# A change to a kernel

A Trainium2 kernel in raw Bass. Each change is traced through the code before it is run; then its result is given, and at the end why.

## The inputs

From the reference program:

~~~python
D_MODEL = 1024
BATCH = 1
SEQ = 256
DEPTH = 2
N_MEM = 256
N_EVEN = (DEPTH + 1) // 2
N_ODD = DEPTH // 2
EPS = 1e-6
ROPE_THETA = 10000.0
GLA_HEADS = 4
GLA_DK = D_MODEL // 16
GLA_DV = D_MODEL // 8
GLA_GATE_RANK = 16
GLA_TAU = 16.0
GLA_CHUNK = 64
SB_HEADS = 8
SB_DH = D_MODEL // 16
SB_Q_BLOCK = 128
MOBA_HEADS = 8
MOBA_DH = D_MODEL // 16
MOBA_BLOCK = 256
MOBA_TOPK = 3
MOBA_Q_BLOCK = 64
RG_WIDTH = D_MODEL // 2
RG_BLOCKS = 8
RG_BDIM = RG_WIDTH // RG_BLOCKS
RG_CONV = 4
RG_C = 8.0
XA_HEADS = 4
XA_DH = D_MODEL // 8
PEER_HEADS = 8
PEER_NKEYS = 128
PEER_N = PEER_NKEYS * PEER_NKEYS
PEER_DQ = D_MODEL // 4
PEER_TOPK = 16
PEER_T_BLOCK = 128
EVEN_WIDTHS = (GLA_HEADS * GLA_DK, GLA_HEADS * GLA_DK, GLA_HEADS * GLA_DV, GLA_HEADS * GLA_DV,
               GLA_GATE_RANK, SB_HEADS * SB_DH, SB_HEADS * SB_DH, SB_HEADS * SB_DH)
EVEN_IN = sum(EVEN_WIDTHS)
EVEN_OUT = GLA_HEADS * GLA_DV + SB_HEADS * SB_DH
ODD_IN = sum(ODD_WIDTHS)
~~~

The reference program's inputs, by name, type and shape:

~~~text
x: float32 [1, 256, 1024]
mem: float32 [1, 256, 1024]
positions: int32 [1, 256]
ev_norm: float32 [1, 1024]
ev_w_in: float32 [1, 1024, 3088]
ev_gla_gate_up: float32 [1, 16, 256]
ev_gla_gate_b: float32 [1, 256]
ev_gla_out_norm: float32 [1, 128]
ev_w_out: float32 [1, 1024, 1024]
od_norm: float32 [1, 1024]
od_w_in: float32 [1, 1024, 2560]
od_q_norm: float32 [1, 64]
od_k_norm: float32 [1, 64]
od_conv_w: float32 [1, 4, 512]
od_conv_b: float32 [1, 512]
od_gate_a_w: float32 [1, 8, 64, 64]
od_gate_a_b: float32 [1, 512]
od_gate_x_w: float32 [1, 8, 64, 64]
od_gate_x_b: float32 [1, 512]
od_lambda: float32 [1, 512]
od_w_out: float32 [1, 1024, 1024]
xa_norm: float32 [2, 1024]
xa_mem_norm: float32 [2, 1024]
xa_wq: float32 [2, 1024, 512]
xa_wkv: float32 [2, 1024, 1024]
xa_q_norm: float32 [2, 128]
xa_k_norm: float32 [2, 128]
xa_wo: float32 [2, 512, 1024]
ffn_norm: float32 [2, 1024]
peer_wq: float32 [2, 1024, 2048]
peer_subkeys: float32 [2, 8, 2, 128, 128]
peer_u: float32 [2, 16384, 1024]
peer_v: float32 [2, 16384, 1024]
~~~

## The kernel

This version passes the check below. Parts that the changes do not touch are left out, as marked.

~~~python
import math
from contextlib import ExitStack
import concourse.bass as bass
import numpy as np
from concourse import mybir
D = 1024
T = 256
M = 256
P = 128
KC = D // P
TT = T // P
LAYERS = 2
BANKS = 8
BANK = 512
EPS = 1e-6
EXP_LN_SET = 6
GLA_H, GLA_DK, GLA_DV, GLA_RANK, GLA_TAU = 4, 64, 128, 16, 16.0
GLA_CHUNK = 64
SB_H, SB_D = 8, 64
MO_H, MO_D = 8, 64
RG_W, RG_CONV, RG_C = 512, 4, 8.0
RG_B = 64
XA_H, XA_D = 4, 128
PE_H, PE_K, PE_KEYS, PE_DQ = 8, 16, 128, 128
EXPERTS = PE_KEYS * PE_KEYS
PAIRS = PE_H * PE_K
EV = dict(gq=0, gk=256, gv=512, gr=1024, gg=1536, sq=1552, sk=2064, sv=2576)
OD = dict(mq=0, mk=512, mv=1024, rx=1536, rg=2048)
RING = 4
BLOCK = 4096
VECS = {}
# ... lines 32 to 38 left out
NVEC = sum(n for _, n in VECS.values())
LEVELS = [P >> i for i in range(8)]
CONSTS = {}
# ... lines 42 to 45 left out
NCONST = sum(n for _, n in CONSTS.values())
G = 8
TURNS = T // G
RECTS = ((0, 1, 16, 0), (1, 3, 8, 16), (4, 4, 4, 40), (8, 8, 1, 56))
CANDS = 64
LATE_EXP = 4
LATE_FLIP = 6
LATE_IN = 8
def constants():
    c = np.zeros((P, NCONST), np.float32)
    def put(name, a):
        at, n = CONSTS[name]
        c[:, at:at + n] = np.asarray(a, np.float32).reshape(P, n)
# ... lines 59 to 76 left out
def picks():
    p, f = np.arange(3 * G)[:, None], np.arange(G * P)[None, :]
    return (p // 3 == f // P).astype(np.dtype("bfloat16"))
def weight_blocks(d):
    def cols(w, at, n=512):
        return w[:, at:at + n].rearrange("(k p) n -> p k n", p=P)
    out = []
    def memory(l):
        out.append((f"xk{l}", cols(d[f"xa_wkv{l}"], 0), f"xk{l}.1"))
        out.append((f"xv{l}", cols(d[f"xa_wkv{l}"], 512), f"xv{l}.1"))
    def rest(l):
        out.append((f"xq{l}", cols(d[f"xa_wq{l}"], 0), f"xq{l}.1"))
        out.append((f"xo{l}", cols(d[f"xa_wo{l}"], 0, 1024), f"xo{l}.3"))
        for b in range(4):
            out.append((f"pq{l}{b}", cols(d[f"peer_wq{l}"], 512 * b), f"pq{l}.{2 * b + 1}"))
        out.append((f"sub{l}", d["subkeys"][l], f"ps{l}.7"))
# ... lines 93 to 107 left out
    def attention(score, flip, mix, heads, per_mix):
        for h in range(heads + 2):
            if h < heads:
                jobs.append(f"{score}{h}")
            if 0 <= h - 1 < heads:
                jobs.append(f"{flip}{h - 1}")
            if h - 2 >= 0 and (h - 2) % per_mix == 0:
                jobs.append(f"{mix}{(h - 2) // per_mix}")
    def memory(l):
        jobs.extend([f"xk{l}.{i}" for i in range(2)] + [f"xkn{l}.{i}" for i in range(2)])
        jobs.extend(f"xv{l}.{i}" for i in range(2))
    def cross(l):
        jobs.append(f"norm_xa{l}")
        jobs.extend([f"xq{l}.{i}" for i in range(2)] + [f"xqn{l}.{i}" for i in range(2)])
        attention(f"xs{l}.", f"xt{l}.", f"xm{l}.", XA_H, 1)
        jobs.extend(f"xo{l}.{i}" for i in range(4))
    def peer(l):
        jobs.append(f"norm_ffn{l}")
        jobs.extend(f"pq{l}.{i}" for i in range(8))
        jobs.extend(f"xr{l}.{i}" for i in range(4))
        jobs.extend(f"ps{l}.{i}" for i in range(8))
        jobs.append(f"pt{l}")
# ... lines 130 to 152 left out
def trunk(nc, d, out_d):
    F, I32, U32, BF = mybir.dt.float32, mybir.dt.int32, mybir.dt.uint32, mybir.dt.bfloat16
    ACT, ALU, AX = mybir.ActivationFunctionType, mybir.AluOpType, mybir.AxisListType
    X = AX.X
    JOB = psum_jobs()
    BLOCKS = weight_blocks(d)
    AT = {name: b for b, (name, _, _) in enumerate(BLOCKS)}
    with ExitStack() as ctx:
        def sb(name, shape, dt=F):
            return ctx.enter_context(nc.sbuf_tensor(name, shape, dt))
        def sem(name):
            return ctx.enter_context(nc.semaphore(name))
# ... lines 165 to 180 left out
        vM = kv[:, 1024:2048].rearrange("p (m n) -> p m n", n=512)
        red = sb("red", [P, T])
        rstd = sb("rstd", [P, T])
        small = sb("small", [P, 256])
        idxT = sb("idxT", [P, T], U32)
# ... lines 186 to 193 left out
        def const(name):
            at, n = CONSTS[name]
            return cst[:, at:at + n]
        def vec(name):
            at, n = VECS[name]
            return vecs[:, at:at + n]
# ... lines 200 to 262 left out
        row_a, row_at, line = sqb[:, 1792:1920], sqb[:, 1920:2048], sqb[:, 1536:1664]
        i16 = rstd[:].bitcast(U32).rearrange("p (c k) -> p c k", k=PE_K)
        eidx, gates = red[:, 0:PAIRS], red[:, PAIRS:2 * PAIRS]
        slot = [arena[:, j * 2 * D:(j + 1) * 2 * D] for j in range(G)]
        x_parts = arena[:, 12288:15360].bitcast(BF).rearrange("p (t c d) -> p t c d", c=3, d=D)
# ... lines 268 to 270 left out
        psum = ctx.enter_context(nc.psum_tensor("psum", [P, BANKS, BANK], F))
# ... lines 272 to 279 left out
        act_chain, dve_chain = sem("act_chain"), sem("dve_chain")
# ... lines 281 to 335 left out
        block = ctx.enter_context(nc.Block())
        def full(eng, name):
            n = JOB[name]
            eng.wait_ge(psum_full[n % BANKS], n // BANKS + 1)
            return psum[:, n % BANKS, :]
        def bank_free(name):
            return psum_free[JOB[name] % BANKS]
        def copied(eng, *names):
            for name in names:
                n = JOB[name]
                eng.wait_ge(psum_free[n % BANKS], n // BANKS + 1)
        def parts(name, n):
            return [f"{name}{i}" for i in range(n)]
        def pairs(ap, n=T):
            return ap[:, 0:2 * n].rearrange("p (a t) -> p a t", t=n)
        NORM = {n: i + 1 for i, n in enumerate(["ev", "mem", "xa0", "ffn0", "od", "xa1", "ffn1"])}
        H = {n: i + 1 for i, n in enumerate(["ev", "xa0", "ffn0", "od", "xa1", "ffn1"])}
        HEAD = {"x0": 0, "m": XA_H, "x1": XA_H + MO_H}
        x_dram = nc.dram_tensor("x_parts", (LAYERS, T * 3, D), BF, kind="Internal").ap()
        def turns(engine, turn, stops=(), done=0):
            if done == 0:
                turn(0, 0)
            for stop, between in (*stops, (TURNS - 2, None)):
                with engine.Fori(done // 2, stop // 2) as n:
                    turn(2 * n + 1, 1)
                    turn(2 * n + 2, 0)
                if between:
                    between()
                done = stop
            turn(TURNS - 1, 1)
        @block.sync
        def _(sp):
# ... lines 368 to 373 left out
            def load(b):
                _, src, _ = BLOCKS[b]
                if b >= RING:
                    full(sp, BLOCKS[b - RING][2])
                dst = ring[:, b % RING, :]
                if len(src.shape) == 3:
                    dst = dst.rearrange("p (k n) -> p k n", n=src.shape[2])
                else:
                    dst = dst[:, 0:src.shape[1]]
                sp.dma_start(dst, src).then_inc(w_loaded[b % RING], 16)
# ... lines 384 to 401 left out
                def fetch(i, odd):
                    if not (isinstance(i, int) and i < 2):
                        sp.wait_ge(spread, G * i + (l * T - G))
                    sp.dma_start(row_turn[:, odd, :], x_dram[l, bass.ds(i * 3 * G, 3 * G), :]).then_inc(row_in[odd], 16)
# ... lines 406 to 410 left out
        def _(pe):
            seen = [0]
            def job(name):
                n = JOB[name]
                assert n == seen[0], (name, n, seen[0])
                seen[0] += 1
                if n >= BANKS:
                    pe.wait_ge(psum_free[n % BANKS], n // BANKS)
                return psum[:, n % BANKS, :], psum_full[n % BANKS]
            def weights(name, shape3=None):
                b = AT[name]
                pe.wait_ge(w_loaded[b % RING], 16 * (b // RING + 1))
                n = shape3 or 512
                return ring[:, b % RING, :].rearrange("p (k n) -> p k n", n=n)
            def mm(out, lhsT, rhs, start=True, stop=True):
                return nc.tensor.matmul(out, lhsT, rhs, start=start, stop=stop)
            def features(name, w, col, rhs, nk=KC):
                o, done = job(name)
                for j in range(2):
                    for k in range(nk):
                        last = mm(o[:, j * T:(j + 1) * T], w[:, k, col + j * P:col + (j + 1) * P],
                                  rhs[:, k, :], k == 0, k == nk - 1)
                last.then_inc(done, 1)
                return last
            def rows(name, w, lhs, tile):
                o, done = job(name)
                for k in range(KC):
                    last = mm(o, lhs[:, k, tile * P:(tile + 1) * P], w[:, k, :], k == 0, k == KC - 1)
                last.then_inc(done, 1)
            def norm(name):
                pe.wait_ge(summed, NORM[name])
                o, done = job(f"norm_{name}")
                mm(o[:, 0:T], ones, red[:]).then_inc(done, 1)
            def memory(l):
                pe.wait_ge(mem_ready, l + 1)
                w = weights(f"xk{l}")
                for i in range(2):
                    features(f"xk{l}.{i}", w, 2 * P * i, mh)
                for i in range(2):
                    pe.wait_ge(k_sq, 4 * l + i + 1)
                    o, done = job(f"xkn{l}.{i}")
                    mm(o, ones, sqb[:, i * 512:(i + 1) * 512]).then_inc(done, 1)
                w = weights(f"xv{l}")
                for i in range(2):
                    rows(f"xv{l}.{i}", w, mh, i)
            def attention(score, flip, mix, heads, per_mix):
                for h in range(heads + 2):
                    if h < heads:
                        score(h)
                    if 0 <= h - 1 < heads:
                        flip(h - 1)
                    if h - 2 >= 0:
                        mix(h - 2)
# ... lines 464 to 474 left out
                def score(h):
                    if h == 0:
                        pe.wait_ge(k_norm, 4 * l + 4)
                    o, done = job(f"xs{l}.{h}")
                    for q in range(TT):
                        last = mm(o[:, q * M:(q + 1) * M], xqT[:, h, q * P:(q + 1) * P], knT[:, h, :])
                    last.then_inc(done, 1)
                def flip(h):
                    pe.wait_ge(probs_norm, at + h + 1)
                    o, done = job(f"xt{l}.{h}")
                    for m in range(2):
                        for q in range(TT):
                            last = nc.tensor.transpose(o[:, m * T + q * P:m * T + (q + 1) * P],
                                                       xp[:, h % 2, q, m * P:(m + 1) * P], ident)
                    last.then_inc(done, 1)
                def mix(h):
                    copied(pe, f"xt{l}.{h}")
                    if h == 0:
                        copied(pe, f"xv{l}.0", f"xv{l}.1")
                    o, done = job(f"xm{l}.{h}")
                    for m in range(2):
                        last = mm(o[:, 0:T], vM[:, m, h * P:(h + 1) * P], xpt[:, h % 2, m, :], m == 0, m == 1)
                    last.then_inc(done, 1)
# ... lines 498 to 502 left out
            def project_out(kind):
                for b in range(2):
                    w = weights(f"{kind}_out{b}")
                    for i in range(2):
                        features(f"{kind}_out{2 * b + i}", w, 2 * P * i, mixT)
# ... lines 508 to 537 left out
                def spread_x(i, j, odd):
                    if j == 0:
                        pe.wait_ge(row_in[odd], 8 * (i + (turn_at + 2 - odd)))
                    if j >= 2 or not isinstance(i, int) or i:
                        pe.wait_ge(dotted, G * i + (at + j - 1))
                    for b in range(2):
                        last = mm(xb[j % 2][:, b * BANK:(b + 1) * BANK], pick[:, j * P:(j + 1) * P],
                                  row_turn[:, odd, b * BANK:(b + 1) * BANK])
                    last.then_inc(spread, 1)
                def turn_back(i):
                    pe.wait_ge(turn_out, i + (turn_at + 1))
                    pe.wait_ge(added, i + (turn_at + 1))
                    pe.sem_inc(turn_seen, 1)
                    for c in range(KC):
                        last = nc.tensor.transpose(po[:, c, :], y_turn[:, c * P:(c + 1) * P], ident[0:G, 0:G])
                    last.then_inc(turned, 1)
# ... lines 554 to 571 left out
                def flip_late():
                    pe.wait_ge(routed, 2 * l + 2)
                    nc.tensor.transpose(late_bank[:, 0:P], eidx, ident)
                    nc.tensor.transpose(late_bank[:, P:2 * P], gates, ident).then_inc(late_flipped, 1)
# ... lines 576 to 614 left out
                    q_, k_ = gqk[:, 0:2], gqk[:, 2:4]
                for par in range(2):
                    r = slice(64 * par, 64 * par + 64)
                    o, done = job(f"lev{li}.{par}")
                    for a in range(2):
                        if li == 0:
                            last = mm(o[:, a * P:(a + 1) * P], k_[r, a, 0:P], q_[r, a, P:T])
                        else:
                            for t in range(TT):
                                c = (2 * a + t) * P
                                last = mm(o[:, c:c + P], k_[r, a, t * P:(t + 1) * P], q_[r, a, t * P:(t + 1) * P])
                    last.then_inc(done, 1)
            pe.wait_ge(scores_in, 1)
            copied(pe, "gv0", "gv1")
            for i in range(2):
                o, done = job(f"glao{i}")
                for j in range(2):
                    h = 2 * i + j
                    a, par = h // 2, h % 2
                    v0, v1 = gv[:, 0, h * P:(h + 1) * P], gv[:, 1, h * P:(h + 1) * P]
                    mm(o[:, j * T:j * T + P], v0, attn[:, par, a, 0, :])
                    mm(o[:, j * T + P:(j + 1) * T], v0, cross01[:, par, a, :], True, False)
                    last = mm(o[:, j * T + P:(j + 1) * T], v1, attn[:, par, a, 1, :], False, True)
                last.then_inc(done, 1)
            for i in range(2):
                copied(pe, f"glao{i}")
                o, done = job(f"glan{i}")
                mm(o, ones, sqb[:, i * 512:(i + 1) * 512]).then_inc(done, 1)
            def sb_score(h):
                r, a = slice(64 * (h % 2), 64 * (h % 2) + 64), h // 2
                if h == 0:
                    copied(pe, "sq0", "sq1", "sk0", "sk1", "sv0", "sv1")
                o, done = job(f"sbz{h}")
                mm(o[:, 0:T], sqk[r, 4 + a, 0:P], sqk[r, a, :])
                mm(o[:, T:T + P], sqk[r, 4 + a, P:T], sqk[r, a, P:T]).then_inc(done, 1)
            def sb_flip(h):
                r, a = slice(64 * (h % 2), 64 * (h % 2) + 64), h // 2
                pe.wait_ge(sb_rem, h + 1)
                rem = sb_log[:, h % 3, :]
                o, done = job(f"sbr{h}")
                mm(o[:, 0:T], const("tri"), rem[:, 0:T], True, False)
                mm(o[:, P:T], ones, rem[:, T:T + P], False, False)
                mm(o[:, 0:T], sqk[r, 4 + a, 0:P], sqk[r, a, :], False, True)
                mm(o[:, T:T + P], const("tri"), rem[:, T:T + P], True, False)
                mm(o[:, T:T + P], sqk[r, 4 + a, P:T], sqk[r, a, P:T], False, True).then_inc(done, 1)
            mix_bank = {}
            def mix64(jobname, h, v, wt):
                if h % 2 == 0:
                    mix_bank["o"] = job(f"{jobname}{h // 2}")
                o, done = mix_bank["o"]
                r = slice(64 * (h % 2), 64 * (h % 2) + 64)
                mm(o[r, 0:T], v[:, 0, h * 64:(h + 1) * 64], wt[:, 0:T], True, False)
                last = mm(o[r, P:T], v[:, 1, h * 64:(h + 1) * 64], wt[:, T:T + P], False, True)
                return last, done
            def sb_mix(h):
                pe.wait_ge(sb_wt, h + 1)
                last, done = mix64("sbo", h, sv, sb_w[:, h % 3, :])
                if h % 2:
                    last.then_inc(done, 1)
                else:
                    last.then_inc(sb_mixed, 1)
            attention(sb_score, sb_flip, sb_mix, SB_H, 2)
            memory(0)
            pe.wait_ge(gla_out, 1)
            copied(pe, *parts("sbo", 4))
            project_out("ev")
            cross(0)
            peer(0)
            norm("od")
            pe.wait_ge(h_ready, H["od"])
            for b, n in enumerate(("mq", "mk")):
                w = weights(f"od_{n}")
                features(f"mqk{2 * b}", w, 0, hT)
                features(f"mqk{2 * b + 1}", w, 256, hT)
            for i in range(4):
                pe.wait_ge(mo_sq, i + 1)
                o, done = job(f"mqkn{i}")
                mm(o, head_ones, sqb[:, i * 512:(i + 1) * 512]).then_inc(done, 1)
            w = weights("od_mv")
            rows("mv0", w, hT, 0)
            rows("mv1", w, hT, 1)
            for n in ("rx", "rg"):
                w = weights(f"od_{n}")
                features(f"{n}0", w, 0, hT)
                features(f"{n}1", w, 256, hT)
            for i in range(4):
                pe.wait_ge(qk_in, i + 1)
                o, done = job(f"rot{i}")
                mm(o, const("rot"), mqk[:, 2 * i:2 * i + 2, :].rearrange("p a t -> p (a t)")).then_inc(done, 1)
            for c in range(4):
                pe.wait_ge(conv_ready, c + 1)
                o, done = job(f"rgate{c}")
                mm(o[:, 0:T], w_rg[:, 0, c, :], xcT[:, c, :])
                mm(o[:, T:2 * T], w_rg[:, 1, c, :], xcT[:, c, :]).then_inc(done, 1)
            def mo_score(h):
                if h == 0:
                    pe.wait_ge(rot_in, 4)
                    copied(pe, "mv0", "mv1")
                r, a = slice(64 * (h % 2), 64 * (h % 2) + 64), h // 2
                o, done = job(f"ms{h}")
                mm(o[:, 0:P], mqkr[r, a, 0:P], mqkr[r, 4 + a, 0:P])
                mm(o[:, P:3 * P], mqkr[r, a, P:T], mqkr[r, 4 + a, :]).then_inc(done, 1)
            def mo_flip(h):
                pe.wait_ge(probs_norm, HEAD["m"] + h + 1)
                o, done = job(f"mt{h}")
                for i in range(3):
                    last = nc.tensor.transpose(o[:, i * P:(i + 1) * P], mp[:, h % 2, i * P:(i + 1) * P], ident)
                last.then_inc(done, 1)
            def mo_mix(h):
                copied(pe, f"mt{h}")
                last, done = mix64("mm", h, mv, mpt[:, h % 2, :])
                if h % 2:
                    last.then_inc(done, 1)
                else:
                    last.then_inc(mo_mixed, 1)
            attention(mo_score, mo_flip, mo_mix, MO_H, 2)
            memory(1)
            pe.wait_ge(mix_dve, 1)
            copied(pe, *parts("mm", 4))
            project_out("od")
            cross(1)
            peer(1)
            assert seen[0] == len(JOB)
        @block.scalar
        def _(act):
            count = [0]
            def link(ins):
                count[0] += 1
                ins.then_inc(act_chain, 1)
                act.wait_ge(act_chain, count[0])
            def fn(out, in_, f, **k):
                return nc.scalar.activation(out, in_, f, **k)
            def exp_and_ln():
                nc.scalar.add_instruction(mybir.InstLoadActFuncSet(
                    name=nc.get_next_instruction_name(), engine=mybir.EngineType.Activation,
                    act_func_set_id=EXP_LN_SET, ins=[], outs=[]))
            def copy_out(name, dst, scale=1.0):
                width = 1
                for n in dst.shape[1:]:
                    width *= n
                o = full(act, name)[0:dst.shape[0], 0:width]
                if len(dst.shape) == 3:
                    o = o.rearrange("p (a t) -> p a t", t=dst.shape[2])
                fn(dst, o, ACT.Copy, scale=scale).then_inc(bank_free(name), 1)
            def square(name, src):
                if NORM[name] > 1:
                    act.wait_ge(summed, NORM[name] - 1)
                fn(sqb[:], src, ACT.Square).then_inc(squared, 1)
            def norm(name):
                o = full(act, f"norm_{name}")
                fn(rstd[:], o[:, 0:T], ACT.Ln, scale=1.0 / D, bias=EPS).then_inc(bank_free(f"norm_{name}"), 1)
                copied(act, f"norm_{name}")
                fn(rstd[:], rstd[:], ACT.Exp, scale=-0.5).then_inc(rstd_ready, 1)
            def project(names, dsts, scales=None):
                for i, (n, x) in enumerate(zip(names, dsts)):
                    copy_out(n, x, (scales or [1.0] * len(names))[i])
            def head_norms(l, kind, src):
                copied(act, f"{kind}{l}.0", f"{kind}{l}.1")
                for i in range(2):
                    fn(sqb[:, i * 512:(i + 1) * 512], src[:, 2 * i:2 * i + 2, :].rearrange("p a t -> p (a t)"),
                       ACT.Square).then_inc(k_sq, 1)
                for i in range(2):
                    o = full(act, f"{kind}n{l}.{i}")
                    r = sqb[:, 1024 + i * 512:1024 + (i + 1) * 512]
                    fn(r, o, ACT.Ln, scale=1.0 / XA_D, bias=EPS).then_inc(bank_free(f"{kind}n{l}.{i}"), 1)
                    copied(act, f"{kind}n{l}.{i}")
                    fn(r, r, ACT.Exp, scale=-0.5).then_inc(k_rstd, 1)
            def memory(l):
                project([f"xk{l}.0", f"xk{l}.1"], [knT[:, 0:2, :], knT[:, 2:4, :]])
                head_norms(l, "xk", knT)
                project([f"xv{l}.0", f"xv{l}.1"], [vM[:, 0, :], vM[:, 1, :]])
            def cross(l):
                copied(act, *parts("ev_out" if l == 0 else "od_out", 4))
                square(f"xa{l}", xT[:].rearrange("p c t -> p (c t)"))
                norm(f"xa{l}")
                project([f"xq{l}.0", f"xq{l}.1"], [xqT[:, 0:2, :], xqT[:, 2:4, :]])
                head_norms(l, "xq", xqT)
                at = HEAD[f"x{l}"]
                def probs_of(h):
                    act.wait_ge(neg_max, at + h + 1)
                    o = full(act, f"xs{l}.{h}")
                    for q in range(TT):
                        ins = fn(xp[:, h % 2, q, :], o[:, q * M:(q + 1) * M], ACT.Exp, scale=XA_D ** -0.5,
                                 bias=small[:, 4 * (h % 2) + q:4 * (h % 2) + q + 1],
                                 accum_out=small[:, 4 * (h % 2) + 2 + q:4 * (h % 2) + 3 + q])
                        if q == 0:
                            link(ins)
                    ins.then_inc(bank_free(f"xs{l}.{h}"), 1)
                for h in range(XA_H + 2):
                    if h < XA_H:
                        probs_of(h)
                    if 0 <= h - 1 < XA_H:
                        copy_out(f"xt{l}.{h - 1}", xpt[:, (h - 1) % 2])
                    if h - 2 >= 0:
                        copy_out(f"xm{l}.{h - 2}", oT[:, h - 2, :])
            def peer(l):
                copied(act, *parts(f"xo{l}.", 4))
                square(f"ffn{l}", xT[:].rearrange("p c t -> p (c t)"))
                norm(f"ffn{l}")
                project([f"pq{l}.{i}" for i in range(8)], [qpT[:, 2 * i:2 * i + 2, :] for i in range(8)])
                for n in range(4):
                    o = full(act, f"xr{l}.{n}")
                    fn(x_rest[:, n, :], o, ACT.Copy).then_inc(bank_free(f"xr{l}.{n}"), 1)
                for g in range(4):
                    copy_out(f"ps{l}.{4 + g}", late[:, g * BANK:(g + 1) * BANK])
                def part(n, c):
                    return x_parts[:, n // 2, c, (n % 2) * BANK:(n % 2 + 1) * BANK]
                for n in range(4):
                    copied(act, f"xr{l}.{n}")
                    fn(part(n, 0), x_rest[:, n, :], ACT.Copy).then_inc(x_hi, 1)
                for n in range(4):
                    act.wait_ge(x_less, 4 * l + n + 1)
                    fn(part(n, 1), x_rest[:, n, :], ACT.Copy).then_inc(x_mid, 1)
                def exponentials(t):
                    act.wait_ge(top_ready, TT * l + t + 1)
                    fn(top, top, ACT.Exp).then_inc(top_exp, 1)
                exponentials(0)
                copied(act, f"pt{l}")
                at, turn_at = l * T, l * TURNS
                def turn(i, odd):
                    for j in range(G):
                        act.wait_ge(dotted, G * i + (at + j + 1))
                        fn(gelus[:, j:j + 1], dots[:, j:j + 1], ACT.Gelu).then_inc(gelu_done, 1)
                        act.wait_ge(gelu_done, G * i + (at + j + 1))
                        act.wait_ge(expert_mm, G * i + (at + j + 1))
                        fn(wts[:, j, j:j + 1], gelus[:, j:j + 1], ACT.Copy,
                           scale=gateT[:, bass.ds(G * i + j, 1)]).then_inc(weighed, 1)
                    act.wait_ge(expert_mm, G * i + (at + 2 * G))
                    if not (isinstance(i, int) and i == 0):
                        act.wait_ge(turned, i + turn_at)
                    fn(y_turn, acc, ACT.Copy).then_inc(turn_out, 1)
                turns(act, turn, [(LATE_EXP, lambda: exponentials(1)),
                                  (LATE_IN + 2, lambda: act.wait_ge(late_in, l + 1))])
            exp_and_ln()
            act.wait_ge(in_x, 16)
            square("ev", xT[:].rearrange("p c t -> p (c t)"))
            act.wait_ge(in_mem, 64)
            square("mem", memT[:].rearrange("p c t -> p (c t)"))
            norm("ev")
            act.wait_ge(h_ready, 1)
            norm("mem")
            act.wait_ge(tables, 1)
            fn(sinT[:], sinT[:], ACT.Sin).then_inc(tables, 1)
            fn(cosT[:], cosT[:], ACT.Sin).then_inc(tables, 1)
            exp_and_ln()
            project(["gq", "gk"], [gqk[:, 0:2, :], gqk[:, 2:4, :]], [GLA_DK ** -0.5, 1.0])
            copy_out("gg", ggT[0:GLA_RANK, :])
            copied(act, "gate")
            link(fn(gl, gy, ACT.Abs))
            link(fn(gl, gl, ACT.Exp, scale=-1.0))
            fn(gl, gl, ACT.Ln, bias=1.0).then_inc(gate_log, 1)
            project(["gv0", "gv1"], [gv[:, 0, :], gv[:, 1, :]])
            project(["sq0", "sq1"], [sqk[:, 0:2, :], sqk[:, 2:4, :]], [SB_D ** -0.5] * 2)
            for li, m in enumerate(LEVELS):
                act.wait_ge(dist_ready, li + 1)
                e = dec[:, li].rearrange("p a (n m) -> p (a n) m", m=2 * m)
                fn(e[:, :, m:], e[:, :, m:], ACT.Exp, scale=1.0 / GLA_TAU).then_inc(decay_ready, 1)
                fn(e[:, :, :m], e[:, :, :m], ACT.Exp, scale=-1.0 / GLA_TAU).then_inc(decay_ready, 1)
            project(["sk0", "sk1"], [sqk[:, 4:6, :], sqk[:, 6:8, :]])
            project(["sv0", "sv1"], [sv[:, 0, :], sv[:, 1, :]])
            project(["gr0", "gr1"], [grT[:, 0:2, :], grT[:, 2:4, :]])
            act.wait_ge(scores_in, 1)
            for i in range(2):
                o = full(act, f"glao{i}")
                link(fn(go[:, 2 * i:2 * i + 2, :], pairs(o), ACT.Copy))
                fn(sqb[:, i * 512:(i + 1) * 512], o, ACT.Square).then_inc(bank_free(f"glao{i}"), 1)
            link(fn(gden, grT, ACT.Exp, scale=-1.0))
            for i in range(2):
                o = full(act, f"glan{i}")
                r = sqb[:, 1024 + i * 512:1024 + (i + 1) * 512]
                fn(r, o, ACT.Ln, scale=1.0 / GLA_DV, bias=EPS).then_inc(bank_free(f"glan{i}"), 1)
                copied(act, f"glan{i}")
                fn(r, r, ACT.Exp, scale=-0.5).then_inc(gla_gate, 1)
            def sb_soften(h):
                o = full(act, f"sbz{h}")[:, 0:3 * P]
                if h >= 3:
                    act.wait_ge(sb_rem, h - 2)
                a = sb_abs[:, h % 3, :]
                link(fn(a, o, ACT.Abs))
                link(fn(a, a, ACT.Exp, scale=-1.0))
                fn(a, a, ACT.Ln, bias=1.0).then_inc(sb_soft, 1)
            def sb_weigh(h):
                o = full(act, f"sbr{h}")[:, 0:3 * P]
                if h >= 3 and (h - 3) % 2 == 0:
                    act.wait_ge(sb_mixed, (h - 3) // 2 + 1)
                fn(sb_w[:, h % 3, :], o, ACT.Exp).then_inc(bank_free(f"sbr{h}"), 1)
            for h in range(SB_H + 2):
                if h < SB_H:
                    sb_soften(h)
                if 0 <= h - 1 < SB_H:
                    sb_weigh(h - 1)
                if h - 2 >= 0 and (h - 2) % 2:
                    copy_out(f"sbo{(h - 2) // 2}", mixT[:, 4 + (h - 2) // 2, :])
            act.wait_ge(gla_out, 1)
            memory(0)
            cross(0)
            peer(0)
            exp_and_ln()
            l1 = small[:, 16:20]
            link(fn(l1, vec("lam"), ACT.Abs))
            link(fn(l1, l1, ACT.Exp, scale=-1.0))
            fn(l1, l1, ACT.Ln, bias=1.0).then_inc(lam_a, 1)
            act.wait_ge(added, TURNS + 1)
            square("od", xT[:].rearrange("p c t -> p (c t)"))
            norm("od")
            act.wait_ge(summed, NORM["od"])
            for i in range(4):
                copy_out(f"mqk{i}", mqk[:, 2 * i:2 * i + 2, :])
                copied(act, f"mqk{i}")
                fn(sqb[:, i * 512:(i + 1) * 512], mqk[:, 2 * i:2 * i + 2, :].rearrange("p a t -> p (a t)"),
                   ACT.Square).then_inc(mo_sq, 1)
            for i in range(4):
                o = full(act, f"mqkn{i}")
                r = sqb[:, i * 512:(i + 1) * 512]
                fn(r, o, ACT.Ln, scale=1.0 / MO_D, bias=EPS).then_inc(bank_free(f"mqkn{i}"), 1)
                copied(act, f"mqkn{i}")
                fn(r, r, ACT.Exp, scale=-0.5).then_inc(mo_rstd, 1)
            project(["mv0", "mv1", "rx0", "rx1", "rg0", "rg1"],
                    [mv[:, 0, :], mv[:, 1, :], rxT[:, 0:2, :], rxT[:, 2:4, :], rgT[:, 0:2, :], rgT[:, 2:4, :]])
            act.wait_ge(lam_b, 1)
            for c in range(4):
                o = full(act, f"rgate{c}")
                for j in range(2):
                    ins = fn(gax[:, c, j, :], o[:, j * T:(j + 1) * T], ACT.Exp, scale=-1.0,
                             bias=small[:, 24 + 4 * j + c:25 + 4 * j + c])
                    if j == 0:
                        link(ins)
                ins.then_inc(bank_free(f"rgate{c}"), 1)
            def mo_probs(h):
                act.wait_ge(neg_max, HEAD["m"] + h + 1)
                s = ms_sb[:, h % 2, :]
                b = 4 * (h % 2)
                link(fn(mp[:, h % 2, 0:P], s[:, 0:P], ACT.Exp, scale=MO_D ** -0.5, bias=small[:, b:b + 1],
                        accum_out=small[:, b + 2:b + 3]))
                fn(mp[:, h % 2, P:3 * P], s[:, P:3 * P], ACT.Exp, scale=MO_D ** -0.5,
                   bias=small[:, b + 1:b + 2], accum_out=small[:, b + 3:b + 4]).then_inc(probs, 1)
            def mo_flipped(h):
                if h >= 2 and h % 2 == 0:
                    act.wait_ge(mo_mixed, h // 2)
                copy_out(f"mt{h}", mpt[:, h % 2, :])
            for h in range(MO_H + 2):
                if h < MO_H:
                    mo_probs(h)
                if 0 <= h - 1 < MO_H:
                    mo_flipped(h - 1)
                if h - 2 >= 0 and (h - 2) % 2:
                    copy_out(f"mm{(h - 2) // 2}", mixT[:, (h - 2) // 2, :])
            act.wait_ge(decay_log, 1)
            link(fn(ra, la, ACT.Exp))
            fn(th, la, ACT.Tanh).then_inc(decay_act, 1)
            act.wait_ge(root_in, 1)
            fn(th, th, ACT.Sqrt).then_inc(root_out, 1)
            fn(rgT, rgT, ACT.Gelu_apprx_tanh).then_inc(rg_gelu, 1)
            exp_and_ln()
            memory(1)
            cross(1)
            peer(1)
        @block.vector
        def _(dve):
            V = nc.vector
            count = [0]
            def step(ins):
                count[0] += 1
                ins.then_inc(dve_chain, 1)
            def settle():
                dve.wait_ge(dve_chain, count[0])
            def link(ins):
                step(ins)
                settle()
            def norm(name, src, gain, dst, ready):
                dve.wait_ge(squared, NORM[name])
                V.tensor_reduce(red[:], sqb[:].rearrange("p (c t) -> p t c", t=T), X, ALU.add).then_inc(summed, 1)
                dve.wait_ge(rstd_ready, NORM[name])
                if name == "mem":
                    link(V.tensor_tensor(dst, src, rstd[:].rearrange("p (a t) -> p a t", a=1).to_broadcast([P, KC, T]), ALU.mult))
                    return
                for c in range(KC):
                    ins = V.scalar_tensor_tensor(dst[:, c, :], src[:, c, :], gain[:, c:c + 1], rstd[:], ALU.mult, ALU.mult)
                    if c < KC - 1:
                        step(ins)
                ins.then_inc(ready, 1)
            def residual(names):
                for i, name in enumerate(names):
                    o = full(dve, name)
                    x2 = xT[:, 2 * i:2 * i + 2, :]
                    V.tensor_tensor(x2, x2, pairs(o), ALU.add).then_inc(bank_free(name), 1)
            def memory(l):
                g = vec(f"xa_mem_norm{l}")
                for c in range(KC):
                    ins = V.tensor_scalar(mh[:, c, :], memT[:, c, :], g[:, c:c + 1], None, ALU.mult)
                    if c < KC - 1:
                        step(ins)
                ins.then_inc(mem_ready, 1)
            def head_norm(l, kind, x_):
                base = 4 * l + (0 if kind == "xk" else 2)
                g = vec(f"xa_{kind[1]}_norm{l}")
                for i in range(2):
                    dve.wait_ge(k_rstd, base + i + 1)
                    v = x_[:, 2 * i:2 * i + 2, :].rearrange("p a t -> p (a t)")
                    V.scalar_tensor_tensor(v, v, g, sqb[:, 1024 + i * 512:1024 + (i + 1) * 512],
                                           ALU.mult, ALU.mult).then_inc(k_norm, 1)
            def cross(l):
                norm(f"xa{l}", xT, vec(f"xa_norm{l}"), hT, h_ready)
                head_norm(l, "xq", xqT)
                at = HEAD[f"x{l}"]
                def maxima(h):
                    o = full(dve, f"xs{l}.{h}")
                    b = 4 * (h % 2)
                    link(V.tensor_reduce(small[:, 8 + b:10 + b], pairs(o, M), X, ALU.max))
                    V.tensor_scalar(small[:, b:b + 2], small[:, 8 + b:10 + b], -(XA_D ** -0.5), None, ALU.mult)\
                        .then_inc(neg_max, 1)
                def divide(h):
                    copied(dve, f"xs{l}.{h}")
                    b = 4 * (h % 2)
                    link(V.reciprocal(small[:, b + 2:b + 4], small[:, b + 2:b + 4]))
                    for q in range(TT):
                        ins = V.tensor_scalar(xp[:, h % 2, q, :], xp[:, h % 2, q, :], small[:, b + 2 + q:b + 3 + q],
                                              None, ALU.mult)
                        if q == 0:
                            step(ins)
                    ins.then_inc(probs_norm, 1)
                for h in range(XA_H + 1):
                    if h < XA_H:
                        maxima(h)
                    if h - 1 >= 0:
                        divide(h - 1)
                residual([f"xo{l}.{i}" for i in range(4)])
            def peer(l):
                norm(f"ffn{l}", xT, vec(f"ffn_norm{l}"), hT, h_ready)
                NEG = -3.0e38
                def best_keys(t, first, n):
                    name = f"ps{l}.{4 * t + first // 4}"
                    o = full(dve, name) if t == 0 else late[:, first // 4 * BANK:(first // 4 + 1) * BANK]
                    if t > 0:
                        copied(dve, name)
                    r = rep[:, first // 4 % 2]
                    halves = range(first, first + n)
                    def src(h):
                        return o[:, h % 4 * P:(h % 4 + 1) * P]
                    for h in halves:
                        step(V.max(s16[:, h, 0:8], src(h)))
                    settle()
                    for h in halves:
                        step(V.max_index(i16[:, h, 0:8], s16[:, h, 0:8], src(h)))
                        ins = V.match_replace(r[:, h % 4, :], s16[:, h, 0:8], src(h), NEG)
                        if t > 0 or h < first + n - 1:
                            step(ins)
                    if t == 0:
                        ins.then_inc(bank_free(name), 1)
                        copied(dve, name)
                    settle()
                    for h in halves:
                        step(V.max(s16[:, h, 8:16], r[:, h % 4, :]))
                    settle()
                    for h in halves:
                        step(V.max_index(i16[:, h, 8:16], s16[:, h, 8:16], r[:, h % 4, :]))
                def candidates():
                    settle()
                    s2 = s16.rearrange("p (h c) k -> p h c k", c=2)
                    for a0, na, nb, at in RECTS:
                        rows_ = s2[:, :, 0, a0:a0 + na].rearrange("p h (k o) -> p h k o", o=1).to_broadcast([P, PE_H, na, nb])
                        cols_ = s2[:, :, 1, 0:nb].rearrange("p h (o k) -> p h o k", o=1).to_broadcast([P, PE_H, na, nb])
                        step(V.tensor_tensor(cand[:, :, at:at + na * nb].rearrange("p h (a b) -> p h a b", b=nb),
                                             rows_, cols_, ALU.add))
                    settle()
                    i2 = i16.rearrange("p (h c) k -> p h c k", c=2)
                    step(V.tensor_scalar(key_table[:, :, 0, :], i2[:, :, 0, :], float(PE_KEYS), float(l * EXPERTS),
                                         ALU.mult, ALU.add))
                    step(V.tensor_copy(key_table[:, :, 1, :], i2[:, :, 1, :]))
                def best_pairs(first, n):
                    heads = range(first, first + n)
                    for h in heads:
                        step(V.max(top[:, h, 0:8], cand[:, h]))
                    settle()
                    for h in heads:
                        step(V.max_index(pos[:, h, 0:8], top[:, h, 0:8], cand[:, h]))
                        step(V.match_replace(crep[:, h], top[:, h, 0:8], cand[:, h], NEG))
                    settle()
                    for h in heads:
                        step(V.max(top[:, h, 8:16], crep[:, h]))
                    settle()
                    for h in heads:
                        step(V.max_index(pos[:, h, 8:16], top[:, h, 8:16], crep[:, h]))
                def ranks():
                    settle()
                    step(V.tensor_copy(small[:, 40:48], top[:, :, 0]))
                    pf = pos.rearrange("p h k -> p (h k)")
                    step(V.tensor_single_scalar(pos8, pf, 3, op=ALU.logical_shift_right))
                    step(V.tensor_single_scalar(pos4, pf, 2, op=ALU.logical_shift_right))
                    settle()
                    V.tensor_tensor(top, top, small[:, 40:48].rearrange("p (h o) -> p h o", o=1).to_broadcast([P, PE_H, PE_K]),
                                    ALU.subtract).then_inc(top_ready, 1)
                    link(V.tensor_scalar(row_a, pos8, -1.0, 0.0, ALU.add, ALU.max))
                    link(V.scalar_tensor_tensor(row_a, pos4, -6.0, row_a, ALU.add, ALU.max))
                    link(V.scalar_tensor_tensor(row_a, pf, -48.0, row_a, ALU.add, ALU.max))
                    step(V.tensor_copy(ab[:, :, 0], row_a))
                    step(V.tensor_scalar(row_at, row_a, 8.0, 8.0, ALU.mult, ALU.add))
                    step(V.tensor_scalar(line, row_a, 4.0, 24.0, ALU.mult, ALU.add))
                    settle()
                    link(V.scalar_tensor_tensor(row_at, row_a, 16.0, row_at, ALU.mult, ALU.min))
                    link(V.scalar_tensor_tensor(line, row_a, 48.0, line, ALU.add, ALU.min))
                    link(V.tensor_tensor(row_at, row_at, line, ALU.min))
                    step(V.tensor_tensor(ab[:, :, 1], pf, row_at, ALU.subtract))
                def chosen(first, n):
                    settle()
                    k0 = 2 * PE_K * first
                    k1 = k0 + 2 * PE_K * n
                    h_ = hot[:, k0:k1]
                    ranks_ = ab.rearrange("p n c -> p (n c)")[:, k0:k1].rearrange("p (n o) -> p n o", o=1)
                    link(V.tensor_tensor(h_, ranks_.to_broadcast([P, k1 - k0, PE_K]),
                                         iota[:].rearrange("p (o k) -> p o k", o=1).to_broadcast([P, k1 - k0, PE_K]),
                                         ALU.is_equal))
                    h4 = h_.rearrange("p (h k c) j -> p h k (c j)", k=PE_K, c=2)
                    keys = key_table[:, first:first + n].rearrange("p h c k -> p h (c k)")\
                        .rearrange("p h (o n) -> p h o n", o=1).to_broadcast([P, n, PE_K, 2 * PE_K])
                    link(V.tensor_tensor(h4, h4, keys, ALU.mult))
                    step(V.tensor_reduce(eidx[:, PE_K * first:PE_K * (first + n)],
                                         h_.rearrange("p (n c) j -> p n (c j)", c=2), X, ALU.add))
                def softmax(t):
                    dve.wait_ge(top_exp, TT * l + t + 1)
                    link(V.tensor_reduce(small[:, 48:56], top, X, ALU.add))
                    link(V.reciprocal(small[:, 56:64], small[:, 48:56]))
                    V.tensor_tensor(gates.rearrange("p (h k) -> p h k", k=PE_K), top,
                                    small[:, 56:64].rearrange("p (h o) -> p h o", o=1).to_broadcast([P, PE_H, PE_K]), ALU.mult)\
                        .then_inc(routed, 1)
# ... lines 1140 to 1158 left out
                softmax(0)
                o = full(dve, f"pt{l}")
                step(V.tensor_copy(idxT[:, 0:P], o[:, 0:P]))
                V.tensor_copy(gateT[:, 0:P], o[:, P:2 * P]).then_inc(bank_free(f"pt{l}"), 1)
                at, turn_at = l * T, l * TURNS
                def add_turn(i):
                    dve.wait_ge(turned, i + (turn_at + 1))
                    xs = xT[:, :, bass.ds(i * G, G)]
                    V.tensor_tensor(xs, xs, po, ALU.add).then_inc(added, 1)
                def turn(i, odd):
                    for j in range(G):
                        dve.wait_ge(gathered[j], 16 * i + 16 * (turn_at + 1))
                        dve.wait_ge(spread, G * i + (at + j + 1))
                        V.tensor_tensor_reduce(out=slot[j][:, 0:D], in0=slot[j][:, 0:D], in1=xb[j % 2], scale=1.0, scalar=0.0,
                                               op0=ALU.mult, op1=ALU.add, accum_out=dots[:, j:j + 1]).then_inc(dotted, 1)
                        dve.wait_ge(dotted, G * i + (at + j + 1))
                        if j == 3 and not (isinstance(i, int) and i == 0):
                            add_turn(i - 1)
                        if isinstance(i, int) and i < LATE_IN and j % 2:
                            route_late((G * i + j) // 2)
# ... lines 1179 to 1197 left out
            norm("mem", memT[:], None, memT[:], None)
            ang, kk = cosT[:], red[:]
            tmp = rstd[:]
            link(V.tensor_copy(ang, sinT[:].bitcast(I32)))
            link(V.tensor_scalar(ang, ang, const("inv_freq"), None, ALU.mult))
# ... lines 1203 to 1213 left out
            V.tensor_scalar(ang, ang, 3.1415925, -3.1415925, ALU.min, ALU.max).then_inc(tables, 1)
            o = full(dve, "gate")
            step(V.tensor_scalar(gy[:, 0, :], o[:, 0:T], vec("gate_b")[:, 0:1], None, ALU.add))
            V.tensor_scalar(gy[:, 1, :], o[:, T:2 * T], vec("gate_b")[:, 1:2], None, ALU.add)\
                .then_inc(bank_free("gate"), 1)
            dve.wait_ge(gate_log, 1)
            link(V.scalar_tensor_tensor(gl, gy, 0.0, gl, ALU.min, ALU.subtract))
            for a in range(2):
                step(V.tensor_tensor_scan(gy[:, a, :], ones_row, gl[:, a, :], 0.0, ALU.mult, ALU.add))
            settle()
            for li, m in enumerate(LEVELS):
                b_ = gy.rearrange("p a (n m) -> p (a n) m", m=2 * m)
                e = dec[:, li].rearrange("p a (n m) -> p (a n) m", m=2 * m)
                V.tensor_tensor(e, b_, b_[:, :, m - 1:m].to_broadcast([P, T // m, 2 * m]), ALU.subtract).then_inc(dist_ready, 1)
            def level_operands(li, m):
# ... lines 1229 to 1240 left out
                step(V.tensor_tensor(qo[:, :, m:], e[:, :, m:], q_[:, :, m:], ALU.mult))
                settle()
                V.tensor_tensor(ko[:, :, :m], e[:, :, :m], k_[:, :, :m], ALU.mult).then_inc(level_in, 1)
                dve.wait_ge(level_in, li + 1)
            def level_scores(li):
                for par in range(2):
                    o = full(dve, f"lev{li}.{par}")
                    if li == 0:
                        ins = V.tensor_copy(cross01[:, par], pairs(o, P))
                    else:
# ... lines 1251 to 1253 left out
                        ins = V.copy_predicated(attn[:, par].rearrange("p a t q -> p (a t) q"), msk,
                                                o.rearrange("p (n q) -> p n q", q=P))
                    ins.then_inc(bank_free(f"lev{li}.{par}"), 1)
                    copied(dve, f"lev{li}.{par}")
            for li, m in enumerate(LEVELS):
# ... lines 1259 to 1264 left out
            def sb_remain(h):
                o = full(dve, f"sbz{h}")[:, 0:3 * P]
                dve.wait_ge(sb_soft, h + 1)
                a, r = sb_abs[:, h % 3, :], sb_log[:, h % 3, :]
                if h >= 3:
                    n = JOB[f"sbr{h - 3}"]
                    dve.wait_ge(psum_full[n % BANKS], n // BANKS + 1)
                V.scalar_tensor_tensor(a, o, 0.0, a, ALU.max, ALU.add).then_inc(bank_free(f"sbz{h}"), 1)
                copied(dve, f"sbz{h}")
                V.scalar_tensor_tensor(r, a, -1.0, const("past"), ALU.mult, ALU.mult).then_inc(sb_rem, 1)
            def sb_mask(h):
                copied(dve, f"sbr{h}")
                w_ = sb_w[:, h % 3, :]
                V.scalar_tensor_tensor(w_, w_, 1.0, const("past"), ALU.min, ALU.mult).then_inc(sb_wt, 1)
# ... lines 1279 to 1323 left out
            for i in range(4):
                o = full(dve, f"rot{i}")
                cb = cosT[:].rearrange("p (o t) -> p o t", o=1).to_broadcast([P, 2, T])
                sn = sinT[:].rearrange("p (o t) -> p o t", o=1).to_broadcast([P, 2, T])
                r = mqkr[:, 2 * i:2 * i + 2, :]
                V.tensor_tensor(r, pairs(o), sn, ALU.mult).then_inc(bank_free(f"rot{i}"), 1)
                copied(dve, f"rot{i}")
                dve.wait_ge(qk_in, 4)
# ... lines 1332 to 1341 left out
            def mo_max(h):
                o = full(dve, f"ms{h}")
                b, s = 4 * (h % 2), ms_sb[:, h % 2, :]
                V.tensor_tensor(s, o[:, 0:3 * P], const("causal"), ALU.add).then_inc(bank_free(f"ms{h}"), 1)
                copied(dve, f"ms{h}")
                step(V.tensor_reduce(small[:, 8 + b:9 + b], s[:, 0:P], X, ALU.max))
                link(V.tensor_reduce(small[:, 9 + b:10 + b], s[:, P:3 * P], X, ALU.max))
                V.tensor_scalar(small[:, b:b + 2], small[:, 8 + b:10 + b], -(MO_D ** -0.5), None, ALU.mult)\
                    .then_inc(neg_max, 1)
            def mo_div(h):
                dve.wait_ge(probs, h + 1)
                b = 4 * (h % 2)
                link(V.reciprocal(small[:, b + 2:b + 4], small[:, b + 2:b + 4]))
                step(V.tensor_scalar(mp[:, h % 2, 0:P], mp[:, h % 2, 0:P], small[:, b + 2:b + 3], None, ALU.mult))
                V.tensor_scalar(mp[:, h % 2, P:3 * P], mp[:, h % 2, P:3 * P], small[:, b + 3:b + 4], None, ALU.mult)\
                    .then_inc(probs_norm, 1)
# ... lines 1358 to 1369 left out
            for c in range(4):
                step(V.tensor_tensor_scan(rden[:, c, :], ra[:, c, :], xcT[:, c, :], 0.0, ALU.mult, ALU.add))
            settle()
            dve.wait_ge(rg_gelu, 1)
            V.tensor_tensor(mixT[:, 4:8, :], rden, rgT, ALU.mult).then_inc(mix_dve, 1)
# ... lines 1375 to 1382 left out
            def take(j, odd):
                nc.gpsimd.indirect_dma_start(slot[j], None, d["experts"],
                                             bass.IndirectOffsetOnAxis(ap=idx_turn[:, odd, j:j + 1], axis=0))\
                    .then_inc(gathered[j], 16)
# ... lines 1387 to 1403 left out
                def turn(i, odd):
                    for j in range(G):
                        pool.wait_ge(expert_mm, G * i + (at + j + 1))
                        pool.sem_inc(slot_taken, 1)
                        take(j, odd)
                def next_indices(i, odd):
                    for j in range(G):
                        pool.wait_ge(gathered[j], 16 * i + 16 * turn_at)
                    nc.gpsimd.tensor_copy(idx_turn[:, odd, :], idxT[:, bass.ds(i * G + G, G)]).then_inc(turn_idx, 1)
                    pool.wait_ge(turn_idx, i + (turn_at + 2))
                def turn_and_next(i, odd):
                    turn(i, odd)
                    next_indices(i, 1 - odd)
# ... lines 1417 to 1424 left out
def kernel(**inputs):
# ... lines 1426 to 1428 left out
    def columns(v, n=P):
        return np.ascontiguousarray(v.reshape(-1, n).T)
    def transposed(x):
        return np.ascontiguousarray(x.T.reshape(-1, P, x.shape[0]).transpose(1, 0, 2))
    vecs = np.zeros((P, NVEC), np.float32)
    def put(name, v):
        at, n = VECS[name]
        vecs[:, at:at + n] = v
# ... lines 1437 to 1474 left out
    d = {n: nc.dram_tensor(f"in_{n}", x.shape, mybir.dt.from_np(x.dtype), kind="ExternalInput").ap()
         for n, x in arrays.items()}
    out_d = nc.dram_tensor("out_0", (P, KC, T), mybir.dt.float32, kind="ExternalOutput").ap()
# ... lines 1478 to 1482 left out
~~~

## The check

Each version is built for the chip and then run in the instruction-level simulator with its race detector on. The run must end, and the outputs must be finite and agree with the reference within bounds. A version can fail by a data race, a semaphore race, a deadlock, NaN or inf, wrong values, a read of memory that it has not written, or a refusal by the build. The simulator fills memory that was never written with NaN and refuses most reads of bytes that still belong to an earlier tile. The race detector takes semaphore waits and drains, with what follows from them, as order. Queue order serves between TensorE's matmuls and transposes, except in the row-tile case below; on another engine it does not order a compute instruction's write after an earlier compute instruction's read, whatever the distance. It also counts as data races, when nothing orders them, two engines on one PSUM bank and 32-partition quadrant, reads included; two matmuls from different row tiles of one tiling mode into one bank and quadrant; and two Pool instructions in which different Q7 cores both read or both write the same 16 partitions, the cores being counted from each operand's start partition. A wait on an engine's compute instruction covers its earlier compute instructions. Most reads of SBUF or PSUM bytes last written under another tensor's name are refused, padding included.

## Change 1, to the kernel above

~~~diff
--- before.py
+++ after.py
@@ -762,8 +762,7 @@
                 fn(sqb[:], src, ACT.Square).then_inc(squared, 1)
             def norm(name):
                 o = full(act, f"norm_{name}")
-                fn(rstd[:], o[:, 0:T], ACT.Ln, scale=1.0 / D, bias=EPS).then_inc(bank_free(f"norm_{name}"), 1)
-                copied(act, f"norm_{name}")
+                link(fn(rstd[:], o[:, 0:T], ACT.Ln, scale=1.0 / D, bias=EPS))
                 fn(rstd[:], rstd[:], ACT.Exp, scale=-0.5).then_inc(rstd_ready, 1)
             def project(names, dsts, scales=None):
                 for i, (n, x) in enumerate(zip(names, dsts)):
@@ -984,7 +983,13 @@
             def norm(name, src, gain, dst, ready):
                 dve.wait_ge(squared, NORM[name])
                 V.tensor_reduce(red[:], sqb[:].rearrange("p (c t) -> p t c", t=T), X, ALU.add).then_inc(summed, 1)
+                o = full(dve, f"norm_{name}")
                 dve.wait_ge(rstd_ready, NORM[name])
+                V.tensor_scalar(red[:], o[:, 0:T], -0.5 / D, -0.5 * EPS, ALU.mult, ALU.add).then_inc(bank_free(f"norm_{name}"), 1)
+                copied(dve, f"norm_{name}")
+                link(V.tensor_tensor(red[:], red[:], rstd[:], ALU.mult))
+                link(V.tensor_tensor(red[:], red[:], rstd[:], ALU.mult))
+                link(V.scalar_tensor_tensor(rstd[:], red[:], 1.5, rstd[:], ALU.add, ALU.mult))
                 if name == "mem":
                     link(V.tensor_tensor(dst, src, rstd[:].rearrange("p (a t) -> p a t", a=1).to_broadcast([P, KC, T]), ALU.mult))
                     return
~~~

### Trace

1. The hunks.
- Hunk 1, ScalarE `norm`: the Ln from `o[:, 0:T]` into `rstd` increments `act_chain` through `link` instead of `bank_free(f"norm_{name}")`. `copied(act, ...)` is removed. The Exp and `rstd_ready` are unchanged.
- Hunk 2, VectorE `norm`: adds `full(dve, ...)`, a `tensor_scalar` from the job's bank into `red` that increments `psum_free`, `copied(dve, ...)`, and three linked instructions on `red` and `rstd`. No new buffer.

2. Ln to Exp on ScalarE. `link` increments `act_chain` and waits for `count[0]`. That replaces the removed wait, so the Exp reads a finished `rstd`.

3. Two engines on the norm bank? ScalarE's Ln reads `o[:, 0:T]`, and the Exp increments `rstd_ready` after the link. VectorE waits `rstd_ready >= NORM[name]` before its PSUM read: 1 for ev, 2 for mem, 3 for xa0, 7 for ffn1. The Trainium skill, PSUM — Partial Sum Buffer, counts read against read on one bank as a collision. Here the reads are sequential.

4. `psum_free` count. Each norm job still gives exactly one increment, now from VectorE. TensorE's `pe.wait_ge(psum_free[n % BANKS], n // BANKS)` for job n+8 covers the VectorE read, and through `rstd_ready` the Ln. `copied(dve)` waits for `n // BANKS + 1`, met only by this instruction: the earlier increments preceded TensorE's job n, which `full(dve)` covers.

5. New write of `red` against TensorE's read `mm(o[:, 0:T], ones, red[:]).then_inc(done, 1)`. `full(dve, f"norm_{name}")` waits on that matmul. The VectorE `tensor_reduce` into `red` precedes it through `summed`. Both are ordered.

6. The chain on VectorE. `copied` orders the first write of `red` before the first `tensor_tensor`, and each later instruction is linked. The gain loop starts after the last `settle`. The next `tensor_reduce` into `red`, and the `kk = red[:]` and `eidx, gates` uses, follow that `settle` as well.

7. New write of `rstd` by VectorE against ScalarE's next Ln. The write follows `rstd_ready`, so it comes after this norm's Ln and Exp.
- ev to mem: ScalarE has `act.wait_ge(h_ready, 1)` before `norm("mem")`, and `h_ready` comes from the last gain instruction, after the new write.
- Does ScalarE's mem Ln depend on VectorE finishing ev first? It already did through `h_ready`.
- Later norms: Ln(k) waits `psum_full`, which follows `summed` k, incremented by a VectorE instruction issued after the `settle` of norm k-1.
- `i16` and `tmp` alias `rstd` on VectorE and follow the same `settle`.

8. A shape of code that could break: the printed `norm` runs reduce and scaling in one call. If VectorE reduced mem before finishing ev, the ev write would clobber `red`. The printed call `norm("mem", memT[:], None, memT[:], None)` is a whole call. ScalarE's `square("mem")` waits only `summed >= 1` and writes `sqb`, not `red`. The VectorE ev call lies in lines left out, and NORM numbers it first.

9. Deadlock? The bank is now freed by VectorE. VectorE reaches that instruction needing `squared` k, `psum_full` of job n and `rstd_ready` k. The original waited on the first and third at the same place, and `rstd_ready` k already implied the second. Between the reduce and the free, VectorE waits on nothing from job n+8. ScalarE's Ln and Exp need only job n. TensorE's next jobs also wait `h_ready`, which comes later than the free. No cycle forms. The order in `psum_jobs` is left out and is not altered.

10. Did anything rely on `psum_free` of a norm job meaning ScalarE's Ln? The only printed `copied(..., f"norm_{name}")` was the removed one. The new increment comes later than the Ln, so any such waiter only gains order.

11. Operands. `tensor_scalar` reads one fp32 PSUM input and writes SBUF, with two float immediates and the same ops as `V.tensor_scalar(row_at, row_a, 8.0, 8.0, ALU.mult, ALU.add)`. Shapes are [128, 256] throughout. The two SBUF inputs both start at partition 0. `o[:, 0:T]` was written by this job's matmul.

12. Values. With S the column sum and x = S/1024 + EPS, the first instruction gives -0.5·S/D - 0.5·EPS = -0.5x. Two multiplies give -0.5·x·y². The last computes `(red + 1.5) * rstd`, that is y(1.5 - 0.5xy²), a Newton step for 1/sqrt(x). For x = 4 and y = 0.5: -2, -1, -0.5, then 1.0 × 0.5 = 0.5. For x = 1e-6 and y = 1000 the result is 1000, finite.

13. Dynamic loops. `norm` is called outside `turns`, so the static `count` values of `act_chain` and `dve_chain` stay consistent. They grow by 7 and 21.

14. Weighing. No step found a fault. The riskiest new accesses are VectorE's read of the norm bank, closed by `dve.wait_ge(rstd_ready, NORM[name])`, and its write of `red`, closed by `full(dve, f"norm_{name}")`. The version is expected to pass.

Verdict before the run: it passes the check (chance of passing: 88 in 100).

### Result

The version passed the check.

## Why change 1 passed

A near version failed with a data race:

~~~text
PsumBankConflict: PSUM bank conflict (core 0): Activation READ(psum) and the earlier DVE READ(psum) both use PSUM bank 0, partitions 0-31, and nothing orders them: the earlier instruction is DVE instruction #7 and engine Activation is only synchronized with DVE instructions through #6.
[cut]
~~~

From that version to this one:

~~~diff
--- before.py
+++ after.py
@@ -985,9 +985,8 @@
                 V.tensor_reduce(red[:], sqb[:].rearrange("p (c t) -> p t c", t=T), X, ALU.add).then_inc(summed, 1)
                 o = full(dve, f"norm_{name}")
-                step(V.tensor_scalar(red[:], o[:, 0:T], -0.5 / D, -0.5 * EPS, ALU.mult, ALU.add))
                 dve.wait_ge(rstd_ready, NORM[name])
-                settle()
-                V.tensor_tensor(red[:], red[:], rstd[:], ALU.mult).then_inc(bank_free(f"norm_{name}"), 1)
+                V.tensor_scalar(red[:], o[:, 0:T], -0.5 / D, -0.5 * EPS, ALU.mult, ALU.add).then_inc(bank_free(f"norm_{name}"), 1)
                 copied(dve, f"norm_{name}")
+                link(V.tensor_tensor(red[:], red[:], rstd[:], ALU.mult))
                 link(V.tensor_tensor(red[:], red[:], rstd[:], ALU.mult))
                 link(V.scalar_tensor_tensor(rstd[:], red[:], 1.5, rstd[:], ALU.add, ALU.mult))
~~~

The riskiest place is the norm job's PSUM bank, which ScalarE's Ln and VectorE's new `tensor_scalar` both read as `o[:, 0:T]`. Both wait on the same `psum_full` count, so `full` alone releases them together. The deciding rule is stated by the check and by the Trainium skill, PSUM — Partial Sum Buffer: two engines on one bank and quadrant collide, reads included, unless a semaphore orders them.

The order comes from `dve.wait_ge(rstd_ready, NORM[name])` standing above the VectorE read. The Exp increments `rstd_ready`, and `link` holds the Exp until the Ln has finished.

The near version had `step(V.tensor_scalar(red[:], o[:, 0:T], ...))` above that wait, so nothing separated the two reads. Its message names an Activation read and an earlier DVE read of bank 0, partitions 0-31. DVE #7 is likely that `tensor_scalar`, and #6 likely the `tensor_reduce` that ScalarE sees through `summed` and the matmul's `psum_full`. Message and skill page agree.

The bank's single `psum_free` increment now sits on its last reader, and `full(dve, f"norm_{name}")` keeps the new write of `red` behind the matmul that reads `red[:]`. The run on a chip: not run.

The trace in hindsight. Step 3 decided it: it placed `dve.wait_ge(rstd_ready, NORM[name])` between the Ln and the VectorE read, the order the near version lacked. One sentence of step 9 is found false for mem: `H` has no entry for mem, and ScalarE waits for `h_ready` 1 before its mem Ln, so that increment comes before the mem bank's free and not later. No deadlock follows, because VectorE's waits before the free need only job n. Step 8 rested on the left-out VectorE ev call, taking its place from `NORM`. Step 9 rested on the partly left-out `psum_jobs`, and step 10 covered only printed `copied` calls. The pass settles these three for the simulator: no clobbered `red`, no deadlock, no harmed waiter on the norm bank's `psum_free`. The near version's fault is absent from the passing version.

To carry over. When a change adds a second engine's read of a PSUM bank that another engine already reads, check that a wait on the first reader's completion stands above the new read; both waiting on the matmul's semaphore does not order them. Check also that the bank's free increment ends up on, or after, the last reader.
